# A change to a kernel

A Trainium2 kernel in raw Bass. Each change is traced through the code before it is run; then its result is given, and at the end why.

## The inputs

From the reference program:

~~~python
D_MODEL = 1024
BATCH = 1
SEQ = 256
DEPTH = 2
DEC_BATCH = 8
DEC_SEQ = 1
PAST_LEN = 2048
PAGE_SIZE = 128
N_META = 16
EPS = 1e-6
N_EVEN = (DEPTH + 1) // 2
N_ODD = DEPTH // 2
D_POOL = D_MODEL // 2
POOL_WINDOWS = (2, 4, 8, 16)
N_POOL_GROUPS = len(POOL_WINDOWS)
POOL_GROUP = D_POOL // N_POOL_GROUPS
POOL_BUF = max(POOL_WINDOWS) - 1
D_SSM = D_MODEL - D_POOL
SSM_GROUP = 16
N_SSM_GROUPS = D_SSM // SSM_GROUP
SSM_STATE = 64
D_FF = 2816
GLA_HEADS = 4
GLA_DK = D_MODEL // 2 // GLA_HEADS
GLA_DV = D_MODEL // GLA_HEADS
GLA_KEY = GLA_HEADS * GLA_DK
GLA_VAL = GLA_HEADS * GLA_DV
GLA_GATE_RANK = 16
GLA_GATE_NORM = 16.0
GLA_CHUNK = 64
META_PAD = (-N_META) % GLA_CHUNK
N_EXPERTS = 8
TOP_K = 2
D_EXPERT = 896
kernel_name = "hybrid_pool_s5_gla_moe_step"
~~~

The reference program's inputs, by name, type and shape:

~~~text
x_prompt: float32 [1, 256, 1024]
x_sample: float32 [8, 1, 1024]
state_pool: float32 [1, 8, 15, 512]
state_s5_re: float32 [1, 8, 32, 64]
state_s5_im: float32 [1, 8, 32, 64]
state_gla: float32 [1, 8, 4, 128, 256]
meta_tokens: float32 [16, 1024]
norm_mix_e: float32 [1, 1024]
w_in_e: float32 [1, 1024, 1024]
w_pool: float32 [1, 4, 128, 128]
pool_scale: float32 [1, 512]
s5_a_re: float32 [1, 32, 64]
s5_a_im: float32 [1, 32, 64]
s5_log_dt: float32 [1, 32]
s5_b_re: float32 [1, 32, 64, 16]
s5_b_im: float32 [1, 32, 64, 16]
s5_c_re: float32 [1, 32, 16, 64]
s5_c_im: float32 [1, 32, 16, 64]
s5_d: float32 [1, 512]
w_glu: float32 [1, 512, 512]
b_glu: float32 [1, 512]
w_out_e: float32 [1, 1024, 1024]
norm_ffn_e: float32 [1, 1024]
ffn_w1: float32 [1, 1024, 2816]
ffn_w3: float32 [1, 1024, 2816]
ffn_w2: float32 [1, 2816, 1024]
norm_mix_o: float32 [1, 1024]
w_in_o: float32 [1, 1024, 3072]
w_gk1: float32 [1, 1024, 16]
w_gk2: float32 [1, 16, 512]
b_gk: float32 [1, 512]
gla_norm: float32 [1, 256]
w_out_o: float32 [1, 1024, 1024]
norm_ffn_o: float32 [1, 1024]
w_router: float32 [1, 1024, 8]
moe_w1: float32 [1, 8, 1024, 896]
moe_w3: float32 [1, 8, 1024, 896]
moe_w2: float32 [1, 8, 896, 1024]
norm_final: float32 [1024]
~~~

## The kernel

This version passes the check below. Parts that the changes do not touch are left out, as marked.

~~~python
import math
import concourse.bass as bass
from concourse import mybir
from contextlib import ExitStack
F32 = mybir.dt.float32
F32R = mybir.dt.float32r
U32 = mybir.dt.uint32
ALU = mybir.AluOpType
ACT = mybir.ActivationFunctionType
AX = mybir.AxisListType
P = 128
D = 1024
DC = D // P
NPROMPT = 272
NSAMP = 8
T = NPROMPT + NSAMP
EPS = 1e-6
NG = 4
PAST = 15
ST = 16
FF = 2816
FC = FF // P
H = 4
DV = 256
VC = DV // P
CH = 68
NCH = NPROMPT // CH
SUB = 17
NSUB = CH // SUB
MID = SUB // 2
NE = 8
EC = 896 // P
CAP = 128
EW = EC * P
HW = EW // 2
NRT = 3
RT = -(-T // NRT)
RT0 = [0, RT, T - RT]
TDVE = 9
NDBL = math.ceil(math.log2(NPROMPT))
DBL0 = 4
NBUF = 3
UT = 16
UNIT = UT * P
SLOTS = 11
W_IN_E, W_GLU, W_OUT_E = 0, 4, 5
FFN_UP = W_OUT_E + 4
FFN_DOWN = FFN_UP + FC
W_IN_O = FFN_DOWN + FC * DC // UT
W_OUT_O = W_IN_O + 12
MOE = W_OUT_O + 4
BODY = 11
RAW = 4
HI_SLOTS, LO_SLOTS = (9, 5, 7), (10, 6, 8)
ROUNDS = (W_IN_O - FFN_UP) // BODY
NIN = W_OUT_O - W_IN_O
OUT_O_SLOTS = (4, 0, 1, 2)
DENSE_POOL, DENSE_GLU, DENSE_OUT, DENSE_DOWN, DENSE_IN_O, DENSE_OUT_O, DENSE_MOE = 8, 12, 16, 24, 32, 56, 64
GATED0 = 4
V_NORM = [0, 8, 16, 24, 32]
V_PSCALE, V_D, V_BGLU, V_BGK, V_GNORM = 40, 44, 48, 52, 56
NVEC = 58
C_ID, C_ONE, C_MASK, C_IOTA = 0, 128, 256, 324
C_CNT, C_RESET, C_EPS = C_IOTA + P, C_IOTA + P + 64, C_IOTA + P + 64 + NPROMPT
C_OWN = C_EPS + 1
C_SLOT = C_OWN + NRT
NCST = C_SLOT + 1
TWO_PI = 2 * math.pi
PI_1 = 6.28125
PI_2 = 0.0019350051879882812
PI_3 = TWO_PI - PI_1 - PI_2
ROUND = 12582912.0
def build(nc, xT_d, vecs_d, cst_d, sel_d, s5p_d, h0_d, bblk_d, cblk_d, past_d, wpool_d, main_d,
          up_d, down_d, gk1_d, gk2_d, router_d, sgla_d,
          yT_d, poolp_d, pools_d, s5p_out, s5s_out, glap_d, glas_d):
    ctx = ExitStack()
    with ctx:
        place = [-(-nc.sbuf_base // 32) * 32]
        where = {}
        def sb(name, shape, dt=F32):
            where[name] = place[0]
            place[0] += -(-4 * math.prod(shape[1:]) // 32) * 32
            return nc.alloc_sbuf_tensor_at(name, shape, dt, offset=where[name])
        def rounded(name, over, first, *shape):
            return nc.alloc_sbuf_tensor_at(name, [P, *shape], F32R, offset=where[over] + 4 * first)
        def sem(name):
            return ctx.enter_context(nc.semaphore(name))
        ring = sb("ring", [P, SLOTS, UNIT])
        xT = sb("xT", [P, DC, T])
        xn = sb("xn", [P, DC, T])
        sq = sb("sq", [P, DC, T])
        rstd = sb("rstd", [P, T])
        vecs = sb("vecs", [P, NVEC])
        cst = sb("cst", [P, NCST])
        ident = cst[:, C_ID:C_ID + P]
        ones = cst[:, C_ONE:C_ONE + P]
        w_hi = [rounded(f"w_hi{n}", "ring", s * UNIT, UT, P) for n, s in enumerate(HI_SLOTS)]
        w_lo = [rounded(f"w_lo{n}", "ring", s * UNIT, UT, P) for n, s in enumerate(LO_SLOTS)]
        x_hi = rounded("x_hi", "sq", 0, DC, T)
        x_lo = rounded("x_lo", "xn", 0, DC, T)
        W = 22400
        work = sb("work", [P, W])
        at = [0]
        def region(*shape, rows=P):
            n = int(math.prod(shape))
            v = work[0:rows, at[0]:at[0] + n]
            at[0] += n
            assert at[0] <= W, at[0]
            if len(shape) == 2:
                v = v.rearrange("p (a b) -> p a b", a=shape[0])
            if len(shape) == 3:
                v = v.rearrange("p (a b c) -> p a b c", a=shape[0], b=shape[1])
            return v
        cosT = region(ST, NPROMPT)
        sinT = region(ST, NPROMPT)
        dyn = at[0]
        rotA = region(2, 2, NPROMPT)
        rotB = sq[:, :, :].rearrange("p a b -> p (a b)")[:, 0:4 * NPROMPT].rearrange("p (j x t) -> p j x t", j=2, x=2)
        scanned = region(2, 2, NPROMPT)
        backC = region(2, 2, NPROMPT)
        backS = region(2, 2, NPROMPT)
        tab_scratch = [work[:, a:a + 2 * P * n].rearrange("p (x j t) -> p x j t", x=2, t=P)
                       for a, n in ((dyn, TDVE), (dyn + 2 * P * TDVE, ST - TDVE), (dyn, ST))]
        sig = backC.rearrange("p a b c -> p (a b c)")[:, 0:2 * T].rearrange("p (a b) -> p a b", a=2)
        cblk = region(2, ST, 32)
        cf = region(3, ST, 32)
        bblk = region(4, 2, P)
        ycat = region(DC, T)
        upad = region(NG, 16 + NPROMPT)
        z = upad.rearrange("p a b -> p (a b)")[:, 0:4 * T].rearrange("p (a b) -> p a b", a=4)
        pbuf = region(NG, NSAMP * 16).rearrange("p g (b t) -> p g b t", b=NSAMP)
        h0 = region(2, ST, NSAMP)
        buS = region(2, ST, NSAMP)
        hS = region(2, ST, NSAMP)
        par = region(20, ST)
        s5p = region(3, ST)
        wpool = region(NG, P)
        glast = region(2, ST)
        nhi = region(ST, NSAMP)
        at[0] = 0
        h_hi = rounded("h_hi", "work", 0, FC, T)
        h_lo = rounded("h_lo", "work", FC * T, FC, T)
        at[0] = 2 * FC * T
        silF = region(3, T)
        hF = region(3, T)
        at[0] = 0
        qT = region(H, T)
        kT = region(H, T)
        vT = region(DC, T)
        gS = region(DC, T)
        gx = region(H, T)
        bT = region(H, NPROMPT)
        mark = at[0]
        qd = region(H, NPROMPT)
        kd = [region(H, NCH * SUB * (i + 1)) for i in range(NSUB)]
        gl = work[:, mark:mark + H * T].rearrange("p (a b) -> p a b", a=H)
        qe = region(H, NPROMPT)
        ke = region(H, NPROMPT)
        elast = region(H, NCH)
# ... lines 160 to 162 left out
        S = region(H, DV)
# ... lines 164 to 182 left out
        selT = region(NE, T)
        pick = region(NRT, CAP, rows=RT)
        xg = region(DC, CAP)
        silG = region(2, HW)
        hs = region(2, HW)
        hG = region(EC, CAP)
        yS = region(D)
        gslot = region(1)
# ... lines 191 to 193 left out
        onesT = region(T, rows=NE)
        top = region(1, rows=1)
        gbc = region(NE, T)
        hM = region(EC, T)
# ... lines 198 to 205 left out
        rtile = [rt[:, n].rearrange("p (t e) -> p t e", t=NRT) for n in range(16)]
        lg, pr, mx8, ix, gates, oh2, taken, postok, gover = rtile[:9]
        idx = sb("idx", [RT, NRT * 8], U32)
        more = sb("more", [1, 1], mybir.dt.int32)
# ... lines 210 to 212 left out
        banks = [ctx.enter_context(nc.psum_tensor(f"bank{i}", [P, 512], F32)) for i in range(2)]
        pairs = [ctx.enter_context(nc.psum_tensor(f"pair{i}", [P, 2, 512], F32)) for i in range(3)]
# ... lines 215 to 222 left out
        dve_link, act_link, pool_link = sem("dve_link"), sem("act_link"), sem("pool_link")
# ... lines 224 to 227 left out
        scan_done, back_done, y_done, y_out = sem("scan_done"), sem("back_done"), sem("y_done"), sem("y_out")
# ... lines 229 to 268 left out
        def unit_end(n):
            if n < W_GLU:
                return dense_done, 2 * (n + 1)
            if n == W_GLU:
                return dense_done, DENSE_GLU + 4
            if n < FFN_UP:
                return dense_done, DENSE_OUT + 2 * (n - W_OUT_E + 1)
            return dense_done, DENSE_OUT_O + 2 * (n - W_OUT_O + 1)
        def slot_of(n):
            return n if n < FFN_UP else OUT_O_SLOTS[n - W_OUT_O]
        def split_used(u):
            if u < FC:
                return up_done, u + 1
            if u < ROUNDS * BODY - 1:
                return down_unit, u - FC + 1
            return dense_done, DENSE_IN_O + 2 * (u - ROUNDS * BODY + 1)
        def back(i, length, depth=3):
            return depth if i >= depth else i + length - max(x for x in range(length) if x % depth == i)
        def bc(ap, shape):
            return ap.broadcast_to(shape)
        def tokens(ap, h=None):
            return ap[:, :, 0:NPROMPT]
        powers = sq[:, :, :].rearrange("p a b -> p (a b)")[:, DC * T - 2 * ST * NDBL:
                                                           ].rearrange("p (n x j) -> p n x j", n=NDBL, x=2)
        def rotation_tables(eng, link, steps, lo, hi, scratch):
            cT, sT = cosT[:, lo:hi], sinT[:, lo:hi]
            for i in steps:
# ... lines 296 to 298 left out
                A, B = scratch[:, 0, 0:hi - lo, 0:m], scratch[:, 1, 0:hi - lo, 0:m]
# ... lines 300 to 312 left out
            def load_main(n, to, done):
                sp.dma_start(ring[:, to, :], main_d[bass.ds(n, 1), :, :].rearrange("o p n -> p (o n)")
                             ).then_inc(done, 16)
# ... lines 316 to 330 left out
            def wait_split(s):
                if s < RAW:
                    sp.wait_ge(w_lo_ready, ROUNDS * BODY + max(range(s, NIN, RAW)) + 1)
                else:
                    k = (HI_SLOTS if s in HI_SLOTS else LO_SLOTS).index(s)
                    sp.wait_ge(*split_used(ROUNDS * BODY + max(range(k, NIN, 3))))
# ... lines 337 to 343 left out
            def load_up(e, k, done):
                sp.dma_start(up_slot[k], up_d[bass.ds(e * DC + k, 1), :, :].rearrange("o p n -> p (o n)")
                             ).then_inc(done, 16)
            def load_down(e, f, done):
                sp.dma_start(down_slot[f], down_d[bass.ds(e * EC + f, 1), :, :].rearrange("o p n -> p (o n)")
                             ).then_inc(done, 16)
            def wait_main(slot):
                first, last = slot
                for s in range(first // UNIT, (last - 1) // UNIT + 1):
                    if s in OUT_O_SLOTS:
                        sp.wait_ge(*unit_end(W_OUT_O + OUT_O_SLOTS.index(s)))
                    else:
                        wait_split(s)
# ... lines 357 to 372 left out
                def load_all(e):
                    for k in range(DC):
                        load_up(e, k, fb_full)
                    for f in range(EC):
                        load_down(e, f, fb_full)
# ... lines 378 to 383 left out
        def _(pool):
            links = [0]
            def link(ins):
                links[0] += 1
                ins.then_inc(pool_link, 1)
                pool.wait_ge(pool_link, links[0])
            pool.wait_ge(s5_pow, 1)
            rotation_tables(nc.gpsimd, link, range(DBL0, NDBL), TDVE, ST, tab_scratch[1])
            for j in range(ST):
                pool.wait_ge(scan_done, j + 1)
# ... lines 394 to 403 left out
            def low_part(r, i):
                pool.wait_ge(w_hi_ready, BODY * r + (i + 1))
                nc.gpsimd.tensor_tensor(w_lo[i % 3][:, :, :], ring[:, i % RAW, :].rearrange("p (t m) -> p t m", m=P),
                                        w_hi[i % 3][:, :, :].bitcast(F32), ALU.subtract).then_inc(w_lo_ready, 1)
# ... lines 408 to 412 left out
            def load_sample(b):
                pool.dma_start(samp[:, b % NBUF], sgla_d[:, b]).then_inc(samp_loaded[b % NBUF], 16)
            def save_sample(b):
                pool.wait_ge(samp_ready, b + 1)
                pool.dma_start(glas_d[:, b], samp[:, b % NBUF]).then_inc(samp_saved[b % NBUF], 16)
# ... lines 418 to 433 left out
        def _(act):
            links = [0]
            def link(ins):
                links[0] += 1
                ins.then_inc(act_link, 1)
                act.wait_ge(act_link, links[0])
            act.dma_start(s5p, s5p_d).then_inc(s5_loaded, 16)
            act.dma_start(xT[:, :, :], xT_d).then_inc(x_loaded, 16)
            act.dma_start(cst[:, :], cst_d).then_inc(cst_loaded, 16)
            act.dma_start(vecs[:, :], vecs_d).then_inc(cst_loaded, 16)
            act.dma_start(cblk, cblk_d).then_inc(late_loaded, 16)
# ... lines 445 to 448 left out
            def squares(i, k):
                if i:
                    act.wait_ge(x_ready, 8 * (i - 1) + k + 1)
                nc.scalar.activation(sq[:, k, :], xT[:, k, :], ACT.Square).then_inc(sq_ready, 1)
            def std(i):
                act.wait_ge(ss_ready, i + 1)
                nc.scalar.activation(rstd[:, :], pairs[2][:, 1, 0:T], ACT.Sqrt, scale=1.0 / D,
                                     bias=cst[:, C_EPS:C_EPS + 1]).then_inc(std_ready, 1)
            act.wait_ge(s5_loaded, 16)
            nc.scalar.activation(par[:, 0], s5p[:, 2], ACT.Exp).then_inc(s5_dt, 1)
# ... lines 459 to 467 left out
            def copy_u(o):
                act.wait_ge(dense_done, o + 1)
                if o < 4:
                    nc.scalar.copy(ycat[:, 4 + o, :], banks[o % 2][:, 0:T]).then_inc(u_copied, 1)
                else:
                    g = o - 4
                    act.wait_ge(late_loaded, 5 * 16)
                    nc.scalar.copy(upad[:, g, 16:], banks[o % 2][:, 0:NPROMPT])
                    nc.scalar.copy(pbuf[:, g, :, PAST], banks[o % 2][:, NPROMPT:T]).then_inc(u_copied, 1)
# ... lines 477 to 493 left out
            for m in range(4):
# ... lines 495 to 497 left out
                nc.scalar.activation(sig[:, m % 2, :], banks[m % 2][:, 0:T], ACT.Sigmoid,
                                     bias=vecs[:, V_BGLU + m:V_BGLU + m + 1]).then_inc(sig_ready, 1)
            def high_part(r, i, used=None):
                per = len(range(i % RAW, BODY, RAW))
                act.wait_ge(raw_full[i % RAW], 16 * per * r + 16 * (i // RAW + 1))
                if used is not None:
                    act.wait_ge(*used)
                nc.scalar.copy(w_hi[i % 3][:, :, :], ring[:, i % RAW, :].rearrange("p (t m) -> p t m", m=P)
                               ).then_inc(w_hi_ready, 1)
# ... lines 507 to 532 left out
            N = ROUNDS * BODY
# ... lines 534 to 551 left out
            DB = DENSE_IN_O
            for o in range(16):
                act.wait_ge(dense_done, DB + o + 1)
                b = banks[(DB + o) % 2][:, 0:T]
                if o < 4:
                    nc.scalar.mul(qT[:, o, :], b, float(P) ** -0.5).then_inc(q_copied, 1)
                elif o < 8:
                    nc.scalar.copy(kT[:, o - 4, :], b).then_inc(q_copied, 1)
# ... lines 560 to 565 left out
            def decay(n):
                t = [qd, *kd, qe, ke, elast][n]
                if n != NSUB + 1:
                    act.wait_ge(dec_arg, n + 1 if n <= NSUB else n)
                nc.scalar.activation(t, bT if n == NSUB + 1 else t, ACT.Exp).then_inc(dec_exp, 1)
            def value_row(b):
                if b >= 2:
                    act.wait_ge(outer_done, b - 1)
                nc.scalar.activation(vblk[:, b % 2], vtokS, ACT.Copy,
                                     scale=cst[0:NSAMP, C_ID + b:C_ID + b + 1]).then_inc(vblk_ready, 1)
            for o in range(16, 24):
                act.wait_ge(dense_done, DB + o + 1)
# ... lines 578 to 593 left out
            def values_as_rows(c):
                act.wait_ge(vtr_done, c + 1)
                if c >= 2:
                    act.wait_ge(kv_done, 2 * (c - 1))
                for u in range(2):
                    last = nc.scalar.copy(vtok[c % 2][:, u * 512:(u + 1) * 512], pairs[0][0:CH, u, :])
                last.then_inc(vtr_copied, 1)
# ... lines 601 to 614 left out
            for h in range(H):
                act.wait_ge(oss_done, h + 1)
                nc.scalar.activation(rms[:, h, :], pairs[h % 2][:, 0, 0:T], ACT.Sqrt, scale=1.0 / DV,
                                     bias=cst[:, C_EPS:C_EPS + 1]).then_inc(ostd_ready, 1)
            for k in range(DC):
                squares(3, k)
# ... lines 621 to 632 left out
            def copy_tokens(e):
                for u in range(2):
                    act.wait_ge(gath_done, 2 * e + (u + 1))
                    nc.scalar.copy(xg[:, 4 * u:4 * u + 4, :],
                                   banks[u][:, :].rearrange("p (a b) -> p a b", a=4)).then_inc(xg_copied, 1)
            def silu(e):
                act.wait_ge(up_used, DC * e + DC)
                nc.scalar.activation(silG, pairs[0][:, :, 0:HW], ACT.Silu).then_inc(silg_done, 1)
            def copy_hidden(e):
                for u in range(2):
                    n = 4 if u == 0 else EC - 4
                    act.wait_ge(tr_done, 2 * e + (u + 1))
                    nc.scalar.copy(hG[:, 4 * u:4 * u + n, :],
                                   banks[u][:, 0:n * CAP].rearrange("p (a b) -> p a b", a=n)).then_inc(hT_copied, 1)
            def copy_output(e):
                act.wait_ge(down_used, EC * e + EC)
                for u in range(2):
                    nc.scalar.copy(yS[:, u * 512:(u + 1) * 512], pairs[2][:, u, :]).then_inc(y_copied, 1)
# ... lines 651 to 686 left out
        def _(dve):
            links = [0]
            def link(ins):
                links[0] += 1
                ins.then_inc(dve_link, 1)
                dve.wait_ge(dve_link, links[0])
            v = nc.vector
            scr = sq[:, :, :].rearrange("p a b -> p (a b)")
            def normalize(i):
                dve.wait_ge(std_ready, i + 1)
                link(v.reciprocal(rstd[:, :], rstd[:, :]))
                for k in range(DC):
                    w = V_NORM[i] + k
                    v.scalar_tensor_tensor(xn[:, k, :], xT[:, k, :], vecs[:, w:w + 1], rstd[:, :],
                                           ALU.mult, ALU.mult).then_inc(xn_ready, 1)
            def residual(first):
                for m in range(DC):
                    dve.wait_ge(dense_done, first + m + 1)
                    v.tensor_tensor(xT[:, m, :], xT[:, m, :], banks[m % 2][:, 0:T], ALU.add).then_inc(x_ready, 1)
# ... lines 706 to 712 left out
            link(v.tensor_scalar(t0, ang, 1.0 / TWO_PI, ROUND, ALU.mult, ALU.add))
            link(v.tensor_scalar(t0, t0, -ROUND, None, ALU.add))
            for part in (PI_1, PI_2, PI_3):
                link(v.scalar_tensor_tensor(ang, t0, -part, ang, ALU.mult, ALU.add))
# ... lines 717 to 728 left out
            link(v.reciprocal(t1, t1))
            link(v.tensor_scalar(t0, lbr, -1.0, None, ALU.add))
            v.tensor_tensor(fr, t0, are, ALU.mult)
            v.tensor_tensor(t3, lbi, aim, ALU.mult)
# ... lines 733 to 749 left out
            v.memset(t4, 0.0).then_inc(s5_pow, 1)
            rotation_tables(nc.vector, link, range(DBL0, NDBL), 0, TDVE, tab_scratch[0])
            def fold():
                free = ycat[:, 0:4, :].rearrange("p a b -> p (a b)")
# ... lines 754 to 764 left out
                link(v.tensor_tensor(w0, w0, w1, ALU.add))
                v.tensor_scalar(cf[:, 2], w0, -1.0, None, ALU.mult).then_inc(s5_folded, 1)
            def windows():
                dve.wait_ge(u_copied, 8)
                cnt = cst[:, C_CNT:C_CNT + 64].rearrange("p (g t) -> p g t", g=NG)
                L = 16 + NPROMPT
                cur = upad
                bufs = [xn[:, :, :].rearrange("p a b -> p (a b)")[:, 0:4 * L].rearrange("p (g t) -> p g t", g=4),
                        scr[:, 4 * NPROMPT:4 * NPROMPT + 3 * L].rearrange("p (g t) -> p g t", g=3)]
                for g in range(NG):
# ... lines 775 to 778 left out
                    link(v.tensor_tensor(new[:, :, s0:], old[:, :, s0:], old[:, :, s0 - w:L - w], ALU.add))
                    link(v.tensor_scalar(ycat[:, g, 0:NPROMPT], new[:, 0, 16:], 1.0 / (2 * w), None, ALU.mult))
                    link(v.tensor_tensor(ycat[:, g, 0:16], new[:, 0, 16:32], cnt[:, g, :], ALU.mult))
                    link(v.tensor_tensor(ycat[:, g, 0:NPROMPT], ycat[:, g, 0:NPROMPT], upad[:, g, 16:],
# ... lines 783 to 787 left out
            def skip(c):
                dve.wait_ge(y_done, 4 * c + 4)
                if c == 0:
                    dve.wait_ge(pool_states, 2 * 16)
                v.scalar_tensor_tensor(z[:, c, 0:NPROMPT], ycat[:, 4 + c, 0:NPROMPT], vecs[:, V_D + c:V_D + c + 1],
                                       pairs[2][:, c % 2, 0:NPROMPT], ALU.mult, ALU.add).then_inc(yp_out, 1)
            dve.wait_ge(late_loaded, 5 * 16)
            def scan(j):
                if j >= 2:
                    dve.wait_ge(back_done, j - 1)
                dve.wait_ge(rot_ready, j + 1)
                g = scanned[:, j % 2]
                m = bc(mag[:, j:j + 1], [P, NPROMPT])
                v.tensor_tensor_scan(g[:, 0], m, rotA[:, j % 2, 0], 0.0, ALU.mult, ALU.add)
                v.tensor_tensor_scan(g[:, 1], m, rotA[:, j % 2, 1], 0.0, ALU.mult, ALU.add).then_inc(scan_done, 1)
            def last_state(j):
                dve.wait_ge(scan_done, j + 1)
                v.tensor_copy(glast[:, :, j:j + 1], scanned[:, j % 2, :, NPROMPT - 1:])
            for j in range(ST):
                if j == TDVE:
                    dve.wait_ge(pool_link, 4 * (NDBL - DBL0))
                dve.wait_ge(bu_done, j + 1)
                src = pairs[j % 2][:, :, 0:NPROMPT]
                A, B = rotA[:, j % 2], rotB[:, j % 2]
# ... lines 812 to 831 left out
            def wide(a):
                return bc(a.unsqueeze(2), shp)
# ... lines 834 to 846 left out
            link(v.tensor_tensor(hS[:, 1], q[4], q[6], ALU.add))
            v.tensor_scalar(nhi, hS[:, 1], -1.0, None, ALU.mult).then_inc(hs_ready, 1)
            cL, sL = cosT[:, :, NPROMPT - 1], sinT[:, :, NPROMPT - 1]
            def times(a, b):
                v.tensor_tensor(t0, glast[:, 0], a, ALU.mult)
                v.tensor_tensor(t1, glast[:, 1], b, ALU.mult)
                v.tensor_tensor(t2, glast[:, 0], b, ALU.mult)
                link(v.tensor_tensor(t3, glast[:, 1], a, ALU.mult))
                v.tensor_tensor(glast[:, 0], t0, t1, ALU.subtract)
                return v.tensor_tensor(glast[:, 1], t2, t3, ALU.add)
# ... lines 857 to 893 left out
            link(v.scalar_tensor_tensor(gx, gx, 0.0, gl, ALU.min, ALU.subtract))
            link(v.tensor_scalar(gx, gx, 1.0 / 16.0, None, ALU.mult))
            for h in range(H):
                last = v.tensor_tensor_scan(bT[:, h, :], cst[:, C_RESET:C_RESET + NPROMPT], gx[:, h, 0:NPROMPT], 0.0,
                                            ALU.mult, ALU.add)
            link(last)
            b_sub = bT.rearrange("p h (n s) -> p (h n) s", s=SUB)
            b_ch = bT.rearrange("p h (n s) -> p (h n) s", s=CH)
            HN = H * NCH
# ... lines 903 to 911 left out
            v.tensor_copy(elast.rearrange("p h n -> p (h n)").unsqueeze(2), b_ch[:, :, CH - 1:CH]).then_inc(dec_arg, 1)
            def decayed(n):
                dve.wait_ge(dec_exp, n + 1)
                if n == 0:
                    v.tensor_tensor(qd, qd, qT[:, :, 0:NPROMPT], ALU.mult).then_inc(dec_ready, 1)
                elif n <= NSUB:
                    w = SUB * n
                    k3 = kd[n - 1].rearrange("p h (n s) -> p h n s", s=w)
                    v.tensor_tensor(k3, k3, k4[:, :, :, 0:w], ALU.mult).then_inc(dec_ready, 1)
                elif n == NSUB + 1:
                    v.tensor_tensor(qe, qe, qT[:, :, 0:NPROMPT], ALU.mult).then_inc(dec_ready, 1)
                else:
                    v.tensor_tensor(ke, ke, kT[:, :, 0:NPROMPT], ALU.mult).then_inc(dec_ready, 1)
            k4 = kT[:, :, 0:NPROMPT].rearrange("p h (n s) -> p h n s", s=CH)
            dve.wait_ge(q_copied, 8)
            for b in range(NSAMP):
                if b < NSUB + 3:
                    decayed(b)
                if b == 0:
                    dve.wait_ge(egs_ready, 1)
                dve.wait_ge(samp_loaded[b % NBUF], 16 * (b // NBUF + 1))
                dve.wait_ge(outer_done, b + 1)
                for h in range(H):
                    last = v.scalar_tensor_tensor(samp[:, b % NBUF, h, :], samp[:, b % NBUF, h, :], egS[:, h, b:b + 1],
                                                  pairs[b % 2][:, h // 2, (h % 2) * DV:(h % 2 + 1) * DV],
                                                  ALU.mult, ALU.add)
                last.then_inc(samp_ready, 1)
            dve.wait_ge(dec_exp, NSUB + 4)
            link(v.memset(attS, 0.0))
            def mask_scores(c):
                if c >= 2:
                    dve.wait_ge(o_done, c - 1)
                dve.wait_ge(att_done, NSUB * (c + 1))
                for i in range(NSUB):
                    w = SUB * (i + 1)
                    a = pairs[2][0:w, 1, 0:H * CH].rearrange("p (h t) -> p h t", h=H)[:, :, SUB * i:w]
                    m = bc(cst[0:w, C_MASK + SUB * i:C_MASK + w].unsqueeze(1), [w, H, SUB])
                    v.tensor_tensor(attS[0:w, c % 2, :, SUB * i:w], a, m, ALU.mult).then_inc(att_copied, 1)
            def keys_as_rows(c):
                dve.wait_ge(ktr_done, c + 1)
                if c:
                    dve.wait_ge(kv_done, 2 * c)
                v.tensor_copy(ketok, pairs[2][0:CH, 0, :]).then_inc(ktr_copied, 1)
            mask_scores(0)
            keys_as_rows(0)
            for c in range(NCH):
                if c + 1 < NCH:
                    mask_scores(c + 1)
                for h in range(H):
                    dve.wait_ge(kv_done, 2 * c + h // 2 + 1)
                    kv = banks[h // 2][:, (h % 2) * DV:(h % 2 + 1) * DV]
                    if c == 0:
                        v.tensor_copy(S[:, h, :], kv).then_inc(S_ready, 1)
                    else:
                        if h == 0:
                            dve.wait_ge(S_ready, H * c)
                        v.scalar_tensor_tensor(S[:, h, :], S[:, h, :], elast[:, h, c:c + 1], kv,
                                               ALU.mult, ALU.add).then_inc(S_ready, 1)
                if c + 1 < NCH:
                    keys_as_rows(c + 1)
            dve.wait_ge(q_copied, 24)
            dve.wait_ge(so_copied, 1)
            dve.wait_ge(o_copied, NCH)
            for k in range(DC):
                last = v.scalar_tensor_tensor(oG[:, k, :], oT[:, k, :], vecs[:, V_GNORM + k % VC:V_GNORM + k % VC + 1],
                                              gS[:, k, :], ALU.mult, ALU.mult)
            link(last)
            for h in range(H + 1):
                if h < H:
                    dve.wait_ge(ostd_ready, h + 1)
                    v.reciprocal(rms[:, h, :], rms[:, h, :]).then_inc(rms_ready, 1)
                if h:
                    dve.wait_ge(rms_ready, h)
                    v.tensor_tensor(oG[:, VC * (h - 1):VC * h, :], oG[:, VC * (h - 1):VC * h, :],
                                    bc(rms[:, h - 1:h, :], [P, VC, T]), ALU.mult).then_inc(og_ready, 1)
            residual(DENSE_OUT_O)
            normalize(3)
            shp = [RT, NRT, NE]
            mx, sm, den = (rsc[:, n] for n in range(3))
            iota = bc(cst[0:RT, C_IOTA:C_IOTA + NE].unsqueeze(1), shp)
            own = bc(cst[0:RT, C_OWN:C_OWN + NRT].unsqueeze(2), shp)
            for b in range(NBUF):
                dve.wait_ge(samp_saved[b], 16 * len(range(b, NSAMP, NBUF)))
            dve.wait_ge(states_out, 3 * 16)
            v.memset(onesT, 1.0)
            dve.wait_ge(logit_done, 1)
            lp = banks[0][0:RT, 0:NRT * NE].rearrange("p (t e) -> p t e", t=NRT)
            link(v.tensor_reduce(mx, lp, AX.X, ALU.max))
            v.tensor_tensor(lg, lp, bc(mx.unsqueeze(2), shp), ALU.subtract).then_inc(shifted, 1)
            dve.wait_ge(exped, 1)
            link(v.tensor_reduce(sm, lg, AX.X, ALU.add))
            link(v.reciprocal(sm, sm))
            link(v.tensor_tensor(pr, lg, bc(sm.unsqueeze(2), shp), ALU.mult))
            for t in range(NRT):
                last = v.max(mx8[:, t, :], pr[:, t, :])
            link(last)
            for t in range(NRT):
                last = v.max_index(idx[:, t * 8:(t + 1) * 8], mx8[:, t, :], pr[:, t, :])
            link(last)
            link(v.tensor_copy(ix.rearrange("p t e -> p (t e)"), idx[:, :]))
            v.tensor_tensor(gates, iota, bc(ix[:, :, 0:1], shp), ALU.is_equal)
            link(v.tensor_tensor(oh2, iota, bc(ix[:, :, 1:2], shp), ALU.is_equal))
            v.tensor_tensor(taken, gates, oh2, ALU.add).then_inc(taken_ready, 1)
            link(v.tensor_tensor(den, mx8[:, :, 0], mx8[:, :, 1], ALU.add))
            link(v.reciprocal(den, den))
            v.tensor_tensor(gates, gates, bc(mx8[:, :, 0:1], shp), ALU.mult)
            link(v.tensor_tensor(oh2, oh2, bc(mx8[:, :, 1:2], shp), ALU.mult))
            link(v.tensor_tensor(gates, gates, oh2, ALU.add))
            link(v.tensor_tensor(gates, gates, bc(den.unsqueeze(2), shp), ALU.mult))
            dve.wait_ge(mtr_done, 1)
            link(v.tensor_copy(mT, banks[1][0:NE, 0:T]))
            link(v.tensor_tensor_scan(posT, onesT, mT, 0.0, ALU.mult, ALU.add))
            link(v.tensor_tensor(mT, mT, posT, ALU.mult))
            v.tensor_scalar(mT, mT, -1.0, None, ALU.add).then_inc(pos_ready, 1)
            dve.wait_ge(ptr_done, 1)
            link(v.tensor_scalar(postok, banks[0][0:RT, 0:NRT * NE].rearrange("p (t e) -> p t e", t=NRT),
                                 1.0, None, ALU.add))
            link(v.tensor_tensor(postok, postok, own, ALU.mult))
            link(v.tensor_scalar(postok, postok, -1.0, None, ALU.add))
            link(v.tensor_reduce(top, banks[0][0:1, 64:64 + NE], AX.X, ALU.max))
            link(v.tensor_scalar(top, top, float(CAP), None, ALU.is_gt))
            v.tensor_copy(more[0:1, 0:1], top).then_inc(more_ready, 1)
            link(v.tensor_scalar(gover, postok, float(CAP), None, ALU.is_ge))
            link(v.tensor_tensor(gover, gover, gates, ALU.mult))
            def make_pick(e):
                v.tensor_tensor(pick, bc(cst[0:RT, C_IOTA:C_IOTA + CAP].unsqueeze(1), [RT, NRT, CAP]),
                                bc(postok[:, :, bass.ds(e, 1)], [RT, NRT, CAP]), ALU.is_equal).then_inc(pick_ready, 1)
            def copy_gates(e, first=False):
                if not first:
                    dve.wait_ge(hidden_ready, e)
                dve.wait_ge(gate_done, e + 1)
                v.tensor_copy(gslot, pairs[2][:, 0, 0:1]).then_inc(gate_copied, 1)
            def hidden(e):
                dve.wait_ge(gate_copied, e + 1)
                dve.wait_ge(silg_done, e + 1)
                v.scalar_tensor_tensor(hs, pairs[1][:, :, 0:HW], gslot[:, 0:1], silG, ALU.mult, ALU.mult
                                       ).then_inc(hidden_ready, 1)
            def add_output(e):
                for m in range(DC):
                    dve.wait_ge(sc_done, DC * e + (m + 1))
                    v.tensor_tensor(xT[:, m, :], xT[:, m, :], banks[m % 2][:, 0:T], ALU.add).then_inc(x_ready, 1)
            make_pick(0)
            copy_gates(0, first=True)
            for e in range(NE):
                dve.wait_ge(pbc_done, e + 1)
                v.tensor_scalar(selT[:, e, :], pairs[2][:, e % 2, 0:T], cst[:, C_SLOT:C_SLOT + 1], None,
                                ALU.is_equal).then_inc(selT_ready, 1)
            dve.wait_ge(gath_done, 2)
            make_pick(1)
            hidden(0)
            copy_gates(1)
            with dve.Fori(1, NE - 1) as e:
                dve.wait_ge(gath_done, 2 * e + 2)
                make_pick(e + 1)
                add_output(e - 1)
                hidden(e)
                copy_gates(e + 1)
            add_output(NE - 2)
            hidden(NE - 1)
            add_output(NE - 1)
            flag = dve.value_load(more[0:1, 0:1], min_val=0, max_val=1)
            with dve.If(flag):
                v.memset(base[:, 0:1], 0.0).then_inc(fb_gated, 1)
                v.memset(base[:, 1:2], 0.0).then_inc(fb_x, 1)
                dve.wait_ge(fb_copied, NE)
                with dve.Fori(0, NE) as e:
                    for i in range(EC):
                        dve.wait_ge(fb_sil, EC * e + (i + 1))
                        v.tensor_tensor(gpre, silM, pairs[0][:, 1, 0:T], ALU.mult).then_inc(fb_gpre, 1)
                        dve.wait_ge(fb_gpre, EC * e + (i + 1))
                        v.tensor_tensor(hM[:, i, :], gpre, gbc[:, bass.ds(e, 1), :].rearrange("p a b -> p (a b)"),
                                        ALU.mult).then_inc(fb_gated, 1)
                    for m in range(DC):
                        dve.wait_ge(fb_down, DC * e + (m + 1))
                        v.tensor_tensor(xT[:, m, :], xT[:, m, :], banks[m % 2][:, 0:T], ALU.add).then_inc(fb_x, 1)
            normalize(4)
        @block.tensor
        def _(pe):
            mm = nc.tensor.matmul
            def slot(n):
                return ring[:, slot_of(n), :].rearrange("p (t m) -> p t m", m=P)
            def unit_loaded(n):
                pe.wait_ge(slot_full[slot_of(n)], 16 if n < FFN_UP else 32)
            def split_product(out, i, tile, hi, lo, start, stop):
                wh, wl = w_hi[i % 3][:, tile, :], w_lo[i % 3][:, tile, :]
                mm(out, wh, hi, start=start, stop=False)
                mm(out, wh, lo, start=False, stop=False)
                return mm(out, wl, hi, start=False, stop=stop)
            def bank_free(d):
                if d < 2:
                    return
                if d < DENSE_POOL + 2:
                    pe.wait_ge(u_copied, d - 1)
                elif d < DENSE_GLU + 2:
                    pe.wait_ge(pool_out, d - DENSE_POOL - 1)
                elif d < DENSE_OUT + 2:
                    pe.wait_ge(sig_ready, d - DENSE_GLU - 1)
                elif d < DENSE_IN_O + 2:
                    pe.wait_ge(x_ready, d - DENSE_OUT - 1)
                elif d < DENSE_OUT_O + 2:
                    pe.wait_ge(q_copied, d - DENSE_IN_O - 1)
                else:
                    pe.wait_ge(x_ready, d - DENSE_OUT_O - 1 + 16)
            def dense(d, unit, tile, kc, rhs, ready=None):
                bank_free(d)
                for k in range(kc):
                    n = unit + (tile + k) // UT
                    if k == 0 or (tile + k) % UT == 0:
                        unit_loaded(n)
                    if ready is not None:
                        pe.wait_ge(ready[0], ready[1](k) if callable(ready[1]) else ready[1] + k + 1)
                    last = mm(banks[d % 2][:, 0:T], slot(n)[:, (tile + k) % UT, :], rhs[:, k, :],
                              start=(k == 0), stop=(k == kc - 1))
                last.then_inc(dense_done, 1)
            def sum_squares(i):
                for k in range(DC):
                    pe.wait_ge(sq_ready, DC * i + k + 1)
                    last = mm(pairs[2][:, 1, 0:T], ones, sq[:, k, :], start=(k == 0), stop=(k == DC - 1))
                last.then_inc(ss_ready, 1)
            pe.wait_ge(cst_loaded, 2 * 16)
            sum_squares(0)
            def project_in(o):
                dense(o, W_IN_E, DC * o, DC, xn, (xn_ready, 0) if o == 0 else None)
            project_in(0)
            project_in(1)
            pe.wait_ge(late_loaded, 5 * 16)
            def y_tile(j):
                c, r = j // 4, 32 * (j % 4)
                if j == 0:
                    pe.wait_ge(s5_folded, 1)
                if j % 4 == 0 and c >= 2:
                    pe.wait_ge(yp_out, c - 1)
                pe.wait_ge(back_done, j + 1)
                out = pairs[2][r:r + 32, c % 2, 0:NPROMPT]
                mm(out, cf[:, 0, j, :], backC[:, j % 2, 0], start=True, stop=False)
                mm(out, cf[:, 1, j, :], backS[:, j % 2, 1], start=False, stop=False)
                mm(out, cf[:, 2, j, :], backS[:, j % 2, 0], start=False, stop=False)
                mm(out, cf[:, 2, j, :], backC[:, j % 2, 1], start=False, stop=True).then_inc(y_done, 1)
            for j in range(ST):
                c, r = j // 4, 32 * (j % 4)
                if j % 4 == 0:
                    pe.wait_ge(u_copied, c + 1)
                if j >= 2:
# ... lines 1155 to 1178 left out
            for m in range(4):
                dense(DENSE_GLU + m, W_GLU, 4 * m, 4, z, (z_ready, 0) if m == 0 else None)
            for m in range(DC):
                if m == 0:
# ... lines 1183 to 1220 left out
            def project_qkvg(o):
                bank_free(DENSE_IN_O + o)
                pe.wait_ge(w_lo_ready, ROUNDS * BODY + o // 2 + 1)
                for k in range(DC):
                    if o == 0:
                        pe.wait_ge(x_lo_ready, DC + k + 1)
                    last = split_product(banks[(DENSE_IN_O + o) % 2][:, 0:T], o // 2, DC * (o % 2) + k,
                                         x_hi[:, k, :], x_lo[:, k, :], k == 0, k == DC - 1)
                last.then_inc(dense_done, 1)
# ... lines 1230 to 1238 left out
            def sample_output(b):
                pe.wait_ge(samp_ready, b + 1)
                for k in range(DC):
                    last = mm(pairs[2][:, 1, b * DC + k:b * DC + k + 1],
                              samp[:, b % NBUF, k // VC, (k % VC) * P:(k % VC + 1) * P],
                              qT[:, k // VC, NPROMPT + b:NPROMPT + b + 1], start=True, stop=True)
                last.then_inc(so_done, 1)
# ... lines 1246 to 1258 left out
            def scores(c):
                for i in range(NSUB):
                    w = SUB * (i + 1)
                    if c == 0:
                        pe.wait_ge(dec_ready, i + 2)
                    if c and i == 0:
                        pe.wait_ge(att_copied, NSUB * c)
                    for h in range(H):
                        last = mm(pairs[2][0:w, 1, h * CH + SUB * i:h * CH + w], kd[i][:, h, c * w:(c + 1) * w],
                                  qd[:, h, c * CH + SUB * i:c * CH + w], start=True, stop=True)
                    last.then_inc(att_done, 1)
            def value_rows(c):
                if c:
                    pe.wait_ge(vtr_copied, c)
                for k in range(DC):
                    last = nc.tensor.transpose(pairs[0][0:CH, k // 4, (k % 4) * P:(k % 4 + 1) * P],
                                               vT[:, k, c * CH:(c + 1) * CH], ident)
                last.then_inc(vtr_done, 1)
            def key_rows(c):
                if c:
                    pe.wait_ge(ktr_copied, c)
                else:
                    pe.wait_ge(dec_ready, 7)
                for h in range(H):
                    last = nc.tensor.transpose(pairs[2][0:CH, 0, h * P:(h + 1) * P],
                                               ke[:, h, c * CH:(c + 1) * CH], ident)
                last.then_inc(ktr_done, 1)
# ... lines 1286 to 1299 left out
            def state_update(c):
                pe.wait_ge(ktr_copied, c + 1)
                for h in range(H):
                    last = mm(banks[h // 2][:, (h % 2) * DV:(h % 2 + 1) * DV], ketok[:, h * P:(h + 1) * P],
                              vtok[c % 2][:, h * DV:(h + 1) * DV], start=True, stop=True)
                    if h % 2:
                        last.then_inc(kv_done, 1)
# ... lines 1307 to 1326 left out
            for m in range(DC):
                dense(DENSE_OUT_O + m, W_OUT_O, DC * m, DC, oG, (og_ready, lambda k: k // VC + 1) if m == 0 else None)
            sum_squares(3)
            pe.wait_ge(xn_ready, 4 * DC)
# ... lines 1331 to 1342 left out
            def expert_rows(src):
                for t in (NRT - 1, *range(NRT - 1)):
                    last = nc.tensor.transpose(banks[1][0:NE, RT0[t]:RT0[t] + RT], src[:, t, :],
                                               cst[0:RT, C_ID:C_ID + RT])
                return last
            pe.wait_ge(taken_ready, 1)
            expert_rows(taken).then_inc(mtr_done, 1)
            pe.wait_ge(pos_ready, 1)
            for t in range(NRT):
                nc.tensor.transpose(banks[0][0:RT, t * NE:(t + 1) * NE], mT[:, RT0[t]:RT0[t] + RT],
                                    cst[0:NE, C_ID:C_ID + NE])
            nc.tensor.transpose(banks[0][0:1, 64:64 + NE], posT[:, T - 1:T], cst[0:NE, C_ID:C_ID + NE]
                                ).then_inc(ptr_done, 1)
            def gather(e):
                pe.wait_ge(pick_ready, e + 1)
                for t in range(NRT):
                    last = mm(pairs[2][:, 0, 0:1], pick[:, t, :], gates[:, t, bass.ds(e, 1)],
                              start=(t == 0), stop=(t == NRT - 1))
                last.then_inc(gate_done, 1)
                for k in range(DC):
                    for t in range(NRT):
                        last = mm(banks[k // 4][:, (k % 4) * CAP:(k % 4 + 1) * CAP], xtok[:, t, k * P:(k + 1) * P],
                                  pick[:, t, :], start=(t == 0), stop=(t == NRT - 1))
                    if k % 4 == 3:
                        last.then_inc(gath_done, 1)
# ... lines 1368 to 1370 left out
                        pe.wait_ge(xg_copied, 2 * e + (k // 4 + 1))
                    pe.wait_ge(up_full[k], 16 * e + 16)
                    for x in range(2):
                        for u in range(2):
                            last = mm(pairs[x][:, u, 0:HW], xg[:, k, :],
                                      up_slot[k][:, x * EW + u * HW:x * EW + (u + 1) * HW],
                                      start=(k == 0), stop=(k == DC - 1))
                    last.then_inc(up_used, 1)
                    if scatter:
                        scatter_chunk(e - 1, k)
            def scatter_chunk(e, m, more_tokens=True):
                if m == 0:
                    pe.wait_ge(y_copied, 2 * e + 2)
                    if more_tokens:
                        pe.wait_ge(xg_copied, 2 * e + 4)
                if m >= 2:
                    pe.wait_ge(x_ready, DC * e + (3 * DC + m - 1))
                mm(banks[m % 2][:, 0:T], yS[:, m * P:(m + 1) * P],
                   selT[:, bass.ds(e, 1), :].rearrange("p a b -> p (a b)"), start=True, stop=True
                   ).then_inc(sc_done, 1)
            def transposes(e):
                pe.wait_ge(hidden_ready, e + 1)
                for f in range(EC):
                    h = hs.rearrange("p a b -> p (a b)")[:, f * P:(f + 1) * P]
                    last = nc.tensor.transpose(banks[f // 4][:, (f % 4) * CAP:(f % 4 + 1) * CAP], h, ident)
                    if f in (3, EC - 1):
                        last.then_inc(tr_done, 1)
            def down(e):
                for f in range(EC):
                    if f % 4 == 0:
                        pe.wait_ge(hT_copied, 2 * e + (f // 4 + 1))
                    pe.wait_ge(down_full[f], 16 * e + 16)
                    for u in range(2):
                        last = mm(pairs[2][:, u, :], hG[:, f, :], down_slot[f][:, u * 512:(u + 1) * 512],
                                  start=(f == 0), stop=(f == EC - 1))
                    last.then_inc(down_used, 1)
            pe.wait_ge(xtr_copied, NRT)
            gather(0)
            pe.wait_ge(sel_loaded, 16)
            pe.wait_ge(gate_copied, 1)
            for e in range(NE):
                if e >= 2:
                    pe.wait_ge(selT_ready, e - 1)
                mm(pairs[2][:, e % 2, 0:T], sel[:, e, :], mT, start=True, stop=True).then_inc(pbc_done, 1)
            up(0)
            pe.wait_ge(selT_ready, NE)
            gather(1)
            pe.wait_ge(xg_copied, 4)
            transposes(0)
            pe.wait_ge(gate_copied, 2)
            down(0)
            with pe.Fori(1, NE - 1) as e:
                up(e, scatter=True)
                pe.wait_ge(x_ready, DC * e + 3 * DC)
                gather(e + 1)
                pe.wait_ge(xg_copied, 2 * e + 4)
                transposes(e)
                pe.wait_ge(gate_copied, e + 2)
                down(e)
            up(NE - 1, scatter=True)
            pe.wait_ge(x_ready, DC * (NE - 1) + 3 * DC)
            transposes(NE - 1)
            down(NE - 1)
            for m in range(DC):
                scatter_chunk(NE - 1, m, more_tokens=False)
            pe.wait_ge(more_ready, 1)
            flag = pe.value_load(more[0:1, 0:1], min_val=0, max_val=1)
            with pe.If(flag):
                pe.wait_ge(x_ready, DC * (NE + 3))
                expert_rows(gover).then_inc(fb_tr, 1)
                pe.wait_ge(fb_gT, 1)
                for e in range(NE):
                    if e >= 2:
                        pe.wait_ge(fb_copied, e - 1)
                    mm(pairs[1][:, e % 2, 0:T], sel[:, e, :], gT, start=True, stop=True).then_inc(fb_gbc, 1)
                with pe.Fori(0, NE) as e:
                    pe.wait_ge(fb_full, 16 * (DC + EC) * e + 16 * (DC + EC))
                    for i in range(EC):
                        pe.wait_ge(fb_gated, EC * e + (i + 1))
                        for x in range(2):
                            for k in range(DC):
                                c = x * EW + i * P
                                last = mm(pairs[0][:, x, 0:T], up_slot[k][:, c:c + P], xn[:, k, :],
                                          start=(k == 0), stop=(k == DC - 1))
                        last.then_inc(fb_up, 1)
                    for m in range(DC):
                        if m == 0:
                            pe.wait_ge(fb_gated, EC * e + (EC + 1))
                        pe.wait_ge(fb_x, DC * e + (m + 1))
                        for f in range(EC):
                            last = mm(banks[m % 2][:, 0:T], down_slot[f][:, m * P:(m + 1) * P], hM[:, f, :],
                                      start=(f == 0), stop=(f == EC - 1))
                        last.then_inc(fb_down, 1)
            sum_squares(4)
def kernel(**inputs):
    import numpy as np
    import concourse.bacc as bacc
    from concourse import mybir as mb
    from concourse.bass_utils import run_bass_kernel_spmd as run
    a = {k: np.asarray(v) for k, v in inputs.items()}
    f = np.float32
    def features(x):
        return x.reshape(x.shape[0], -1, P).transpose(2, 1, 0)
    def tiles(w):
        K, M = w.shape
        return w.reshape(K // P, P, M // P, P).transpose(2, 0, 1, 3)
    def units(t, n):
        t = t.reshape(-1, n, P, P)
        return t.transpose(0, 2, 1, 3).reshape(t.shape[0], P, n * P)
    x = np.concatenate([a["meta_tokens"], a["x_prompt"][0], a["x_sample"][:, 0]], axis=0)
    ins = {"xT": features(x)}
    vec = np.concatenate([a["norm_mix_e"][0], a["norm_ffn_e"][0], a["norm_mix_o"][0], a["norm_ffn_o"][0],
                          a["norm_final"], a["pool_scale"][0], a["s5_d"][0], a["b_glu"][0], a["b_gk"][0],
                          a["gla_norm"][0]])
    ins["vecs"] = vec.reshape(-1, P).T
    cst = np.zeros((P, NCST), f)
    cst[:, C_ID:C_ID + P] = np.eye(P)
    cst[:, C_ONE:C_ONE + P] = 1
    cst[:CH, C_MASK:C_MASK + CH] = np.triu(np.ones((CH, CH)))
    cst[:, C_IOTA:C_IOTA + P] = np.arange(P)
    cst[:, C_SLOT] = np.arange(P)
    cst[:, C_OWN:C_OWN + NRT] = 1
    cst[:NRT * RT - T, C_OWN + NRT - 1] = 0
    for g in range(NG):
        cst[:, C_CNT + 16 * g:C_CNT + 16 * g + 16] = 1.0 / np.minimum(np.arange(16) + 1, 2 << g)
    cst[:, C_RESET:C_RESET + NPROMPT] = np.arange(NPROMPT) % CH != 0
    cst[:, C_EPS] = EPS
    ins["cst"] = cst
    sel = np.zeros((NE, NE, P), f)
    sel[np.arange(NE), np.arange(NE)] = 1
    ins["sel"] = sel
    def states(s):
        s = s.reshape(s.shape[:-2] + (ST, P))
        return np.moveaxis(np.moveaxis(s, -1, 0), -1, 1)
    G = 2 * ST
    logdt = np.broadcast_to(a["s5_log_dt"][0][:, None], (G, 64))
    ins["s5p"] = np.stack([states(a["s5_a_re"][0]), states(a["s5_a_im"][0]), states(logdt)], 1)
    ins["h0"] = np.stack([states(a["state_s5_re"][0]), states(a["state_s5_im"][0])], 1)
    bb = np.zeros((4, 2, 16, 4, 2, 2, 64), f)
    cc = np.zeros((2, 64, 2, ST, 2, 16), f)
    for x_, (bn, cn) in enumerate((("s5_b_re", "s5_c_re"), ("s5_b_im", "s5_c_im"))):
        bt = a[bn][0].reshape(4, 4, 2, 64, 16)
        ct = a[cn][0].reshape(ST, 2, 16, 64)
        for g in range(2):
            bb[:, g, :, :, x_, g, :] = bt[:, :, g].transpose(1, 3, 0, 2)
            cc[g, :, x_, :, g, :] = ct[:, g].transpose(2, 0, 1)
    ins["bblk"] = bb.reshape(P, 4, 2, P)
    ins["cblk"] = cc.reshape(P, 2, ST, 32)
    ins["past"] = a["state_pool"][0].reshape(NSAMP, PAST, NG, P).transpose(3, 2, 0, 1)
    ins["wpool"] = a["w_pool"][0].transpose(1, 0, 2)
    win = tiles(a["w_in_e"][0])
    up = np.stack([tiles(a["ffn_w1"][0]), tiles(a["ffn_w3"][0])], 1)
    ins["main"] = np.concatenate([units(t, UT) for t in (
        np.concatenate([win[4:], win[:4]]), tiles(a["w_glu"][0]), tiles(a["w_out_e"][0]), up,
        tiles(a["ffn_w2"][0]), tiles(a["w_in_o"][0]), tiles(a["w_out_o"][0]))])
    ins["up"] = np.concatenate([a["moe_w1"][0], a["moe_w3"][0]], axis=2).reshape(NE * DC, P, 2 * EW)
    ins["down"] = a["moe_w2"][0].reshape(NE * EC, P, D)
    ins["gk1"] = a["w_gk1"][0].reshape(DC, P, 16).transpose(1, 0, 2)
    ins["gk2"] = a["w_gk2"][0]
    ins["router"] = a["w_router"][0].reshape(DC, P, NE).transpose(1, 0, 2)
    ins["sgla"] = a["state_gla"][0].transpose(2, 0, 1, 3)
    outs = [("yT", (P, DC, T)), ("poolp", (P, NG, PAST)), ("pools", (P, NG, NSAMP, PAST)),
            ("s5prompt", (P, 2, ST)), ("s5samp", (P, 2, ST, NSAMP)), ("glap", (P, H, DV)),
            ("glas", (P, NSAMP, H, DV))]
    nc = bacc.Bacc("TRN2", target_bir_lowering=False, num_devices=1)
    arrays, args = {}, []
    for name, v in ins.items():
        v = np.ascontiguousarray(v)
        arrays["in_" + name] = v
        args.append(nc.dram_tensor("in_" + name, v.shape, mb.dt.from_np(v.dtype), kind="ExternalInput").ap())
    for name, shape in outs:
        args.append(nc.dram_tensor("out_" + name, shape, mb.dt.float32, kind="ExternalOutput").ap())
    build(nc, *args)
    r = run(nc, [arrays], core_ids=[0]).results[0]
    o = {name: np.asarray(r["out_" + name]) for name, _ in outs}
    y = o["yT"].transpose(2, 1, 0).reshape(T, D)
    poolp = o["poolp"].transpose(2, 1, 0).reshape(1, 1, PAST, NG * P)
    pools = o["pools"].transpose(2, 3, 1, 0).reshape(1, NSAMP, PAST, NG * P)
    s5p = o["s5prompt"].transpose(1, 2, 0).reshape(2, 1, 1, G, 64)
    s5s = o["s5samp"].transpose(1, 3, 2, 0).reshape(2, 1, NSAMP, G, 64)
    glap = o["glap"].transpose(1, 0, 2)[None, None]
    glas = o["glas"].transpose(1, 2, 0, 3)[None]
    res = (y[None, 16:NPROMPT], y[NPROMPT:, None], poolp, pools, s5p[0], s5s[0], s5p[1], s5s[1], glap, glas)
    return tuple(np.ascontiguousarray(v) for v in res)
~~~

## The check

Each version is built for the chip and then run in the instruction-level simulator with its race detector on. The run must end, and the outputs must be finite and agree with the reference within bounds. A version can fail by a data race, a semaphore race, a deadlock, NaN or inf, wrong values, a read of memory that it has not written, or a refusal by the build. The simulator fills memory that was never written with NaN and refuses most reads of bytes that still belong to an earlier tile. The race detector takes semaphore waits and drains, with what follows from them, as order. Queue order serves between TensorE's matmuls and transposes, except in the row-tile case below; on another engine it does not order a compute instruction's write after an earlier compute instruction's read, whatever the distance. It also counts as data races, when nothing orders them, two engines on one PSUM bank and 32-partition quadrant, reads included; two matmuls from different row tiles of one tiling mode into one bank and quadrant; and two Pool instructions in which different Q7 cores both read or both write the same 16 partitions, the cores being counted from each operand's start partition. A wait on an engine's compute instruction covers its earlier compute instructions. Most reads of SBUF or PSUM bytes last written under another tensor's name are refused, padding included.

## Change 1, to the kernel above

~~~diff
--- before.py
+++ after.py
@@ -36,7 +36,7 @@
 NRT = 3
 RT = -(-T // NRT)
 RT0 = [0, RT, T - RT]
-TDVE = 9
+TDVE = 8
 NDBL = math.ceil(math.log2(NPROMPT))
 DBL0 = 4
 NBUF = 3
~~~

### Trace

1. One hunk: `TDVE = 9` becomes 8. It is read in three places:
   - `tab_scratch`, views into `work` from `dyn`.
   - Both doubling calls of `rotation_tables`: Vector columns 0..TDVE, Pool columns TDVE..ST.
   - The guard `if j == TDVE: dve.wait_ge(pool_link, 4 * (NDBL - DBL0))`.

   No PSUM bank or semaphore is added.

2. Shapes. Vector takes 8 columns with a scratch of `2*P*8` = 2048 words. Pool takes columns 8..15, with `ST - TDVE` = 8 and also 2048 words. In `scratch[:, 0, 0:hi - lo, 0:m]`, `hi - lo` is 8 and the view holds 8. NDBL = ceil(log2 272) = 9, so the steps are 4..8. The code for m is left out, but doubling gives 16, 32, 64, 128 and finally 272 - 256 = 16, against t = 128. The shapes fit, and the operands remain fp32 SBUF operands.

3. Guard count. Pool links once per linked instruction. The target 4 * 5 = 20 depends on the steps and not on the column split. The first Pool column is now 8, and the guard now fires at j = 8. The tables are therefore ready before column 8 is used, and the count agrees.

4. Addresses. `cosT` and `sinT` take 2*16*272 = 8704 words, so `dyn` = 8704. Relative to `dyn`, each of the next regions is 2*2*272 = 1088 words:
   - `rotA` 0..1088
   - `scanned` 1088..2176
   - `backC` 2176..3264
   - `backS` 3264..4352

   Vector scratch is now 0..2048 (formerly 0..2304). Pool scratch is now 2048..4096 (formerly 2304..4096). The end stays inside `backS`, so no new space is taken.

5. Does the moved Pool scratch touch a buffer that Vector writes early? The old start of 2304 lay past the end of `scanned` at 2176, so Pool scratch met only `backC` and `backS`. The new start of 2048 lies inside `scanned`. Slot 1 of `scanned` is 1632..2176, and its x = 1 half is 1904..2176. The overlap is 2048..2176, which is 128 words on every partition. Pool's A view at j = 0, m = 128 is exactly 2048..2176. Smaller steps touch its first 16, 32 or 64 words.

6. Who writes `scanned[:, 1]`, and after which waits? For j = 1, `scan` skips `back_done` because `j >= 2` is false. It waits for `rot_ready` at 2, then writes through `v.tensor_tensor_scan(g[:, 1], m, rotA[:, j % 2, 1], ...)`. The explicit `pool_link` wait comes only at j = 8. By then `scan(1)` must already have been issued, since `bu`/rotation slots alternate over two buffers.

7. Could `rot_ready` carry the order from Pool? Pool's stream runs `rotation_tables(...)`, then `for j in range(ST): pool.wait_ge(scan_done, j + 1)`. Pool cannot supply `rot_ready` 1 after that wait, because `scan(0)` itself needs it. The increment for j = 1 is in left-out lines. The printed rotation operands `src`, `A`, `B` are set up in Vector's own loop, which indicates a Vector increment. `bu_done` comes from TensorE, whose products use `bblk` and `ycat`, filled by ACT and DMA. Nothing printed there waits on Pool's tables.

8. Later trips. `scan(2)` waits for `back_done` 1, which Pool signals after its tables, and each later scan does likewise. At j = 15, `back_done` 14 closes the same question. `scan(0)` writes 1088..1632, clear of 2048. Of the scans, only `scan(1)` meets Pool scratch without an order. Issue on two engines gives none, since the Trainium skill (the architecture page) says engines run in parallel and synchronize only through semaphores.

9. The opposite overlap: Vector scratch 0..2048 against Pool's writes. Pool writes `backC` from 2176 only after `scan_done`, later in Vector's stream than its tables. Vector's whole-width early scratch `tab_scratch[2]`, 0..4096, precedes `s5_pow`, on which Pool waits. Both close. The two doubling scratches meet at 2048 without sharing a word.

10. Weighing. Shapes, guard and space hold. The fault is that Pool's table scratch now shares words 2048..2176 with `scanned[:, 1]`, which `scan(1)` writes with no visible dependence on Pool's doublings. If the timings coincide, values would be spoiled too, but the missing order exists on every schedule and the detector reports it. The remaining doubt is a Pool dependence hidden in the left-out lines. The forecast is a data race in SBUF between Pool's `rotation_tables` and Vector's second scan.

Verdict before the run: it fails with a data race (chance of passing: 6 in 100).

### Result

The version failed with a data race.

~~~text
RaceCondition: Single-core race (core 0)
WRITE(work_64) without proper synchronization with prior op READ(work_64) which is Pool instruction #17, but this WRITE is only synchronized with Pool instructions through #4.
Prior Instruction I-607 :  PL TensorTensor wait:S[pool_link]>=7 out=[dt.float32@work_64_set+6560:[[22400, 128], [272, 8], [1, 32]]] in=[dt.float32@work_64_set+10752:[[22400, 128], [128, 8], [1, 32]], dt.float32@work_64_set+11776:[[22400, 128], [128, 8], [1, 32]]] op=AluOpType.add  update:S[pool_link]++1
Current Instruction I-1753 : DVE TensorScalarPtr out=[dt.float32@work_64_set+10608:[[22400, 128], [1, 272]]] in=[dt.float32@work_64_set+21361:[[22400, 128], [0, 272]], 0, dt.float32@work_64_set+9520:[[22400, 128], [1, 272]]] op0=AluOpType.mult reverse0=False op1=AluOpType.add reverse1=False apply_transpose=False is_tensor_scalar_addr=False is_scalar_tensor_tensor=True is_tensor_tensor_scan=True negate_second_output=False  update:S[scan_done]++1
~~~

## Trying a fix

Steps 5, 6 and 8 found it: Pool's read at +10752 is `dyn` + 2048, and the Vector write at +10608 is `scan(1)`'s second half, `dyn` + 1904 to 2176. Pool's scratch must start past `scanned`; moving it needs no wait before `pool_link` reaches 20.

~~~diff
--- before.py
+++ after.py
@@ -121,5 +121,5 @@
         backS = region(2, 2, NPROMPT)
         tab_scratch = [work[:, a:a + 2 * P * n].rearrange("p (x j t) -> p x j t", x=2, t=P)
-                       for a, n in ((dyn, TDVE), (dyn + 2 * P * TDVE, ST - TDVE), (dyn, ST))]
+                       for a, n in ((dyn, TDVE), (dyn + 8 * NPROMPT, ST - TDVE), (dyn, ST))]
         sig = backC.rearrange("p a b c -> p (a b c)")[:, 0:2 * T].rearrange("p (a b) -> p a b", a=2)
         cblk = region(2, ST, 32)
~~~

Pool scratch becomes `dyn` + 2176 to 4224, clear of `scanned` and inside `backC` and `backS`, which end at 4352. Vector keeps 0 to 2048, and the split and counts stay. The newly used words 2176 to 2304 and 4096 to 4224 are the risk: likely only Pool's later rotation back writes them at this stage, after its linked tables. A hidden early use in left-out lines is the remaining doubt, and it looks small. Chance of passing: 92 in 100.

The patched version passed the check.

The pass confirms that moving Pool's scratch past `scanned` ends the reported race; the patched version was not run on a chip. It cures the fault by address and adds no wait. Column 8 stays with Pool, and neither doubling scratch now uses the 128 words from 2048 to 2176. "newly used words 2176 to 2304 and 4096 to 4224" holds for Pool's scratch against the first kernel, where Vector's own scratch covered the former; Pool's scratch in the failing version already used it. That only Pool writes them at this stage was a guess at left-out lines.

## Why change 1 failed

The check's rule decides: a write must be ordered, by semaphore waits or drains and what follows from them, after another engine's earlier read of the same bytes. Before the change Pool's table scratch and the scan needed no such order, because Pool's scratch began at relative 2304 and `scanned` ended at 2176. A run on a chip can go wrong too: the Trainium skill's architecture page calls unsynced concurrent access to the same memory a real hazard. Tables or scan results could be spoiled, depending on timing.

The trace in hindsight. Steps 5, 6 and 8 decided it, and they hold on the point that matters: the scratch overlaps the second half of slot 1, and the first trips skip the wait on `back_done`.

Step 7 rested on left-out lines for `rot_ready` and `bu_done`. The failing run settles that doubt, since it found no sufficient order from Pool. Step 8's claim that Pool signals `back_done`, and step 9's claims that Pool writes `backC` and that `tab_scratch[2]` is used early, also rest on left-out lines. Step 6's remark on alternating slots rests on the printed `rotA[:, j % 2]`, and the finding needs it: `scan(1)` has to come before the `pool_link` wait at j = 8. The patched version passed with the same column split, so the address of the scratch was the fault, and the split itself was sound.

To carry over. When a constant that splits work between two engines also sets a scratch offset, recompute which aliased regions the moved scratch meets, and check the first loop trips, where a guard such as `if j >= 2` skips the wait.
